# Two modulated attention layers, each followed by routed expert feed-forwards

A Trainium2 kernel in Tile, and a series of changes to it. Each change is traced through the code, then its result is given.

The first modulation rows come from `w_ada` products on the TensorE, and the normalised input is transposed by matmuls and split into `hh` and `hl`, a high and a low float32r part that `mm3` multiplies with equally split weight granules. `gemm` applies each granule to `hh` and `hl` in two halves of 512 columns through PSUM tiles of tag `mm`, and the sliding, gating and pair routines turn the results into the branch outputs. A router then picks two of 32 experts per row, `picks` and `route_in` build the slot tables, and `moe` gathers rows, runs `unit` on 32 rows at a time and scatters the products. Rows beyond the fixed capacities are handled by a loop under `tc.If(n > 0)`. Generated semaphores order the engines, slot counts per tag limit the tiles in flight, and `later` adds hand-written ordering edges.

## The inputs

The reference program's inputs, by name, type and shape:

~~~text
x: float32 [1, 1024, 1024]
c: float32 [1, 1024]
positions: int32 [1, 1024]
rel_bias: float32 [32, 8]
w_ada: float32 [1, 1024, 6144]
b_ada: float32 [1, 6144]
norm1_g: float32 [1, 1024]
w_in: float32 [1, 1024, 3840]
sinks: float32 [1, 8]
gm_ln_g: float32 [1, 512]
gm_ln_b: float32 [1, 512]
gm_w_s: float32 [1, 4, 128, 128]
gm_b_s: float32 [1, 4, 128]
p_a: float32 [1, 512, 1024]
p_b: float32 [1, 512, 1024]
w_o: float32 [1, 1024, 1024]
norm2_g: float32 [1, 1024]
w_router_g: float32 [1, 1024, 4]
b_router_g: float32 [1, 4]
w_router_e: float32 [1, 1024, 32]
b_router_e: float32 [1, 32]
w_gate: float32 [1, 32, 1024, 512]
w_up: float32 [1, 32, 1024, 512]
w_down: float32 [1, 32, 512, 1024]
final_g: float32 [1024]
c_2: float32 [1, 1024]
w_ada_2: float32 [1, 1024, 6144]
b_ada_2: float32 [1, 6144]
g_mix_2: float32 [1, 1024]
w_in_2: float32 [1, 1024, 3072]
g_dil_out_2: float32 [1, 512]
g_sb_out_2: float32 [1, 512]
w_out_2: float32 [1, 1024, 1024]
g_ffn_2: float32 [1, 1024]
w_group_2: float32 [1, 1024, 4]
w_expert_2: float32 [1, 1024, 32]
w_gate_2: float32 [1, 32, 1024, 512]
w_up_2: float32 [1, 32, 1024, 512]
w_down_2: float32 [1, 32, 512, 1024]
g_final_2: float32 [1024]
~~~

## The kernel

This version passes the check below. Parts that the changes do not touch are left out, as marked.

~~~python
from contextlib import ExitStack
from itertools import chain
import concourse.bass as bass
import concourse.tile as tile
from concourse import mybir
from concourse.masks import make_identity
FT = mybir.dt.float32
FR = mybir.dt.float32r
HF = mybir.dt.float16
I32 = mybir.dt.int32
AF = mybir.ActivationFunctionType
OP = mybir.AluOpType
AX = mybir.AxisListType
PSUM = bass.MemoryType.PSUM
P = 128
T = 1024
D = 1024
NB = T // P
KD = D // P
NE = 32
FE = 512
EPS = 1e-6
NEG = -1e30
U = 32
PRE, NPRE = 15, 3
CAPS = {1: (8, 7, 7, 5, 5, 4) + (3,) * 5 + (2,) * 10 + (1,) * 8 + (1, 2, 2),
        2: (7, 6, 5, 4) + (3,) * 6 + (2,) * 14 + (1,) * 5 + (1, 2, 2)}
NQ = max(-(-sum(c) // 4) for c in CAPS.values())
NOV = 48
FAR = 1 << 20
V_AT = 3
LATE = {1: (2, 3, 5), 2: (2, 3, 4, 5, 6, 7)}
def bcast(ap, n=P):
    return bass.AP(tensor=ap.tensor, offset=ap.offset, ap=[[0, n]] + [list(a) for a in ap.ap])
# ... lines 35 to 37 left out
FILL = {0: (1, 3, 5, 7), 1: (1, 3, 5, 7), 2: (1, 3, 5), 3: (1, 3, 5)}
class Shared:
    def __init__(self, kern, own, tags):
        self.kern, self.own, self.tags = kern, own, {t: [2 * i, 2 * i + 1] for i, t in enumerate(tags)}
    def tile(self, shape, dt, tag=None, name=None, bufs=1):
        if tag not in self.tags:
            return self.own.tile(shape, dt, tag=tag or name, name=name, bufs=bufs)
        at = self.tags[tag]
        at.reverse()
        return self.kern.held(at[1], shape, dt, name)
class Kern:
    def __init__(self, tc, ctx, a, out, scr, phases):
# ... lines 50 to 52 left out
        self.ident = cp.tile([P, P], FT, name="ident")
        make_identity(nc, self.ident)
        self.ones = cp.tile([P, P], FT, name="ones")
        nc.vector.memset(self.ones, 1.0)
        self.mhalf = cp.tile([P, 16], FT, name="mhalf")
# ... lines 58 to 64 left out
    def pool(self, name, bufs=1, psum=False, side=None):
        kw = {"space": PSUM} if psum else {}
        return self.tc.tile_pool(name=name, bufs=bufs, side=side, reuse_waits="tile", **kw)
    def held(self, i, shape, dt, name):
        return self.keep.tile(shape, dt, tag=f"k{i}", name=name, bufs=1)
    def later(self, op, first, why, sync=True):
        kind = mybir.DependencyClass.Sync if sync else mybir.DependencyClass.NoSync
        self.tc.add_manual_dep(op.ins, first.ins.name, mybir.DependencyInfo(kind, mybir.DependencyReason.DATA),
                               reason=why)
    def split(self, pool, src, shape, tag, bufs=None, eng=None):
        nc = self.nc
        kw = {} if bufs is None else {"bufs": bufs}
        hi = pool.tile(shape, FR, tag=tag + "h", name=tag + "h", **kw)
        lo = pool.tile(shape, FR, tag=tag + "l", name=tag + "l", **kw)
        nc.scalar.activation(hi, src, AF.Copy)
        (eng or nc.vector).tensor_sub(lo, src, hi.bitcast(FT))
        return hi, lo
    def mm3(self, ps, lh, ll, rh, rl, first, last):
        nc = self.nc
        o = nc.tensor.matmul(ps, lh, rh, start=first, stop=False)
# ... lines 85 to 87 left out
    def rstd(self, pool, ms, tag, bufs=None):
        kw = {} if bufs is None else {"bufs": bufs}
        r = pool.tile(list(ms.shape), FT, tag=tag, name=tag, **kw)
# ... lines 91 to 93 left out
    def ada_tile(self, which, p, bufs, r, h, i):
        wt = p.tile([P, 2, 512], FT, tag="wa", name="wa", bufs=bufs)
        self.last = self.nc.sync.dma_start(wt, self.a[f"w_ada{which}"][4 * r + i, :, 2 * h:2 * h + 2, :])
        return wt
    def ada_first(self, which, p, pp, n):
        nc = self.nc
        ws = [self.ada_tile(which, p, n, 0, *divmod(m, 4)) for m in range(n)]
        cs = p.tile([P, KD, 32], FT, name="cs32")
        nc.vector.memset(cs, 0.0)
        nc.vector.tensor_copy(cs[:, :, 0], self.cond(which))
        yield
        ps = pp.tile([P, 512], FT, tag="mm", name="mm", bufs=2)
        for h in range(4):
            for i in range(4):
                w = ws.pop(0) if ws else self.ada_tile(which, p, n, 0, h, i)
# ... lines 109 to 111 left out
        self.row0 = p.tile([P, 512], FT, name="row0")
# ... lines 113 to 116 left out
    def ada_rows(self, which, p, pp, rounds):
# ... lines 118 to 120 left out
        if 0 in rounds:
            self.row0 = p.tile([P, 512], FT, name="row0", bufs=1)
            nc.gpsimd.memset(self.row0, 0.0)
        for r in rounds:
            accs = []
            for i in range(4):
                acc = p.tile([P, 512], FT, name="acc", bufs=4)
                for h in range(4):
                    wt = p.tile([P, 2, 512], FT, name="wa", bufs=3)
# ... lines 130 to 138 left out
            ps = pp.tile([P, 512], FT, name="aps", bufs=1)
# ... lines 140 to 143 left out
    def mod_store(self, which, p, r, ps):
# ... lines 145 to 150 left out
        row = p.tile([P, 512], FT, tag="arow", name="arow", bufs=1)
        mod = self.scr(f"mod{which}", [12, 512])
        b = p.tile([P, 512], FT, tag="abias", name="abias", bufs=1)
        g = p.tile([P, 512], FT, tag="again", name="again", bufs=1)
# ... lines 155 to 162 left out
    def mod_cols0(self, which, pp, tag, bufs):
        nc = self.nc
        ps = pp.tile([P, 512], FT, tag=tag, name="mfps", bufs=bufs)
# ... lines 166 to 169 left out
    def mod_first(self, which, sums):
        nc, cp = self.nc, self.cp
        ab = cp.tile([P, 2, KD], FT, name=f"ab{which}_0")
        bg = cp.tile([P, 3, KD], FT, name=f"bg{which}")
# ... lines 174 to 179 left out
    def cond(self, which):
        nc = self.nc
        if which not in self.cs:
            c = self.cp.tile([P, KD], FT, name=f"c{which}")
            nc.scalar.dma_start(c, self.a[f"c{which}"])
            self.cs[which] = self.cp.tile([P, KD], FT, name=f"cs{which}")
            nc.scalar.activation(self.cs[which], c, AF.Silu)
        return self.cs[which]
    def route_constants(self):
        nc, cp = self.nc, self.cp
        G = nc.gpsimd
        rk = self.rk = {}
        def iota(name, shape, pattern, base, cm=0, dt=FT):
            rk[name] = cp.tile(shape, dt, name="rk_" + name)
            G.iota(rk[name], pattern=pattern, base=base, channel_multiplier=cm, allow_small_or_imprecise_dtypes=True)
        def upper(name, n, dt):
            t = rk[name] = cp.tile([n, n], dt, name="rk_" + name)
            G.memset(t, 1.0)
            if name != "one":
                G.affine_select(t, t, pattern=[[1, n]], base=-1, channel_multiplier=-1, compare_op=OP.is_ge, fill=0.0)
        iota("it", [NE, NOV], [[1, NOV]], 0)
        iota("ith", [P, P], [[1, P]], 0, 0, HF)
        iota("down", [P, 8], [[-1, 8]], 8)
        iota("er", [NE, NE], [[-1, NE]], NE - 1)
        iota("kp", [NE, NPRE], [[-1, NPRE]], -1)
        iota("ec", [NE, 1], [[0, 1]], 0, 1)
        iota("val", [P, 2 * NB], [[P, 2 * NB]], 1, 1)
        t = rk["first"] = cp.tile([P, 2 * NPRE], FT, name="rk_first")
        first, caps = slots_of(1)
        for i in range(NPRE):
            G.memset(t[:, i:i + 1], float(first[NE - NPRE + i] + 1))
            G.memset(t[:, NPRE + i:NPRE + i + 1], float(caps[NE - NPRE + i]))
        upper("tri", P, HF)
        upper("one", P, HF)
        upper("t32", NE, FT)
    def mod_cols(self, which, pp, tag, j):
        nc, cp = self.nc, self.cp
        mod = self.scr(f"mod{which}", [12, 512])
        ab = cp.tile([P, 2, KD], FT, name=f"ab{which}_{j}")
        m = cp.tile([16, P], FT, name="mcm")
        nc.scalar.dma_start(m, mod[2 * j:2 * j + 4, :].rearrange("a (b p) -> (a b) p", p=P))
        ps = pp.tile([P, 512], FT, tag=tag, name="mcps")
# ... lines 222 to 225 left out
    def mod_row(self, pool, which, j, name, after=None, t=None):
        t = pool.tile([P, D], FT, name=name) if t is None else t
# ... lines 228 to 232 left out
    def gemm(self, pp, w, x, evac, halves=(0, 1), after=None):
        for half in halves:
            s = slice(half * 512, half * 512 + 512)
            ps = pp.tile([P, 512], FT, tag="mm", name="mm", bufs=2)
            for k in range(KD):
                o = self.mm3(ps, w[0][:, k, :], w[1][:, k, :], x[0][:, k, s], x[1][:, k, s], k == 0, k == KD - 1)
                if k == 0 and after is not None:
                    self.later(o, after, "evenly among the scores", False)
            evac(half, ps)
    def granule(self, pool, src, bufs=2, after=None, eng=None):
        raw = pool.tile([P, KD, P], FT, tag="graw", name="graw", bufs=2)
        self.load = self.nc.sync.dma_start(raw, src)
        if after is not None:
            self.later(self.load, after, "urgent loads first", False)
        return self.split(pool, raw, [P, KD, P], "g", bufs, eng if after is None else self.nc.gpsimd)
    def put_q(self, qs, half, ps):
        nc = self.nc
        s = slice(half * 512, half * 512 + 512)
        for h in range(2):
            a, o = slice(64 * h, 64 * h + 64), slice(64 - 64 * h, 128 - 64 * h)
            nc.scalar.activation(qs[h][a, s], ps[a], AF.Copy, scale=0.125)
            nc.vector.scalar_tensor_tensor(qs[h][o, s], ps[a], 0.125, qs[h][a, s].bitcast(FT),
                                           op0=OP.mult, op1=OP.subtract)
    def put_k(self, kh, kl, half, ps, after=None):
        nc = self.nc
        s = slice(half * 512, half * 512 + 512)
        for h in range(2):
            a, o = slice(64 * h, 64 * h + 64), slice(64 - 64 * h, 128 - 64 * h)
            nc.scalar.activation(kh[h][a, s], ps[a], AF.Copy)
            nc.vector.tensor_sub(kl[h][a, s], ps[a], kh[h][a, s].bitcast(FT))
            for t in (kh, kl):
                copy = nc.gpsimd.tensor_copy(t[h][o, s], t[h][a, s])
                if after is not None:
                    self.later(copy, after, "norm first", False)
    def put_v(self, pool, pp, vt, half, ps):
        nc = self.nc
        v = pool.tile([P, 512], FT, name="vT", bufs=1)
        nc.scalar.activation(v, ps, AF.Copy)
        pt = pp.tile([P, 4, P], FT, tag="tp", name="tp", bufs=2)
        for i in range(4):
            nc.tensor.transpose(pt[:, i, :], v[:, i * P:(i + 1) * P], self.ident)
        nc.vector.tensor_copy(vt[:, 4 * half:4 * half + 4, :], pt)
    def scores(self, pp, qs, kh, kl, qb):
# ... lines 276 to 279 left out
        for c0, c1 in cuts:
            sc = pp.tile([P, 512], FT, tag="sc", name="sc", bufs=3)
# ... lines 282 to 287 left out
    def t5_flag(self, ahead):
        nc, tc, a = self.nc, self.tc, self.a
        flag = self.cp.tile([1, 2], I32, name="t5flag")
        with self.pool("t5f") as p, self.pool("t5fps", 1, psum=True) as pp:
            n = 93
            pos = p.tile([n, 2, 11], I32, name="pos")
# ... lines 294 to 296 left out
            df = p.tile([n, 11], I32, name="df")
            nc.gpsimd.tensor_tensor(df, pos[:, 1], pos[:, 0], op=OP.subtract)
            ne = p.tile([n, 11], FT, name="ne")
            nc.vector.tensor_scalar(ne, df, 1.0, None, op0=OP.not_equal)
            fl = p.tile([n, 1], FT, name="fl")
            nc.vector.tensor_reduce(fl, ne, axis=AX.X, op=OP.max)
            ps = pp.tile([P, 512], FT, name="ps")
# ... lines 304 to 309 left out
    def t5_loads(self, p):
        nc, a = self.nc, self.a
        rb = p.tile([NE + 1, 8], FT, name="rb")
        nc.vector.memset(rb[NE:], 1.0)
        nc.scalar.dma_start(rb[:NE], a["rel_bias"])
        oh = p.tile([NE + 1, 384], FT, name="oh")
# ... lines 316 to 318 left out
    def t5_rows(self, p, pp, rb, oh, rows):
        nc = self.nc
        for h in range(8):
            rr = p.tile([NE + 1, P], FT, name="rr", bufs=2)
            nc.vector.tensor_copy(rr, rb[:, h:h + 1].to_broadcast([NE + 1, P]))
            ps = pp.tile([P, 512], FT, tag="mm", name="mm", bufs=2)
            nc.tensor.matmul(ps[:, :384], rr, oh, start=True, stop=True)
            nc.vector.tensor_copy(rows[h], ps[:, :384])
    def t5_tables(self, rows, after):
        nc = self.nc
        tall = self.scr("t5all", [9, 4, P, 2, 256])
        flat = self.scr("t5flat", [8, P, 384])
        for h, row in enumerate(rows):
            self.later(nc.sync.dma_start(flat[h], row), after, "urgent loads first")
        for h in range(8):
            skew = bass.AP(tensor=flat.tensor, offset=flat.offset + h * P * 384 + 127, ap=[[383, P], [1, 256]])
            nc.sync.dma_start(tall[0, h % 4, :, h // 4, :], skew)
        return tall
    def t5_general(self, tall):
        nc, tc, a = self.nc, self.tc, self.a
        with self.pool("tg") as p:
            rb = p.tile([P, NE, 8], FT, name="rb")
            nc.gpsimd.dma_start(rb, bcast(a["rel_bias"].rearrange("b h -> (b h)")).rearrange(
                "p (b h) -> p b h", h=8))
            for n in range(NB):
                q = p.tile([P, 1], I32, name="q", bufs=2)
                nc.gpsimd.dma_start(q, a["positions"][0, n * P:(n + 1) * P].rearrange("(p o) -> p o", o=1))
                k = p.tile([P, 256], I32, name="k", bufs=2)
# ... lines 347 to 349 left out
                d = p.tile([P, 256], I32, name="d", bufs=2)
                nc.gpsimd.tensor_tensor(d, q.to_broadcast([P, 256]), k, op=OP.subtract)
                f = p.tile([P, 256], FT, name="f", bufs=2)
                nc.vector.tensor_scalar(f, d, 0.0, 128.0, op0=OP.max, op1=OP.min)
                acc = p.tile([P, 8, 256], FT, name="acc", bufs=2)
                nc.vector.memset(acc, 0.0)
                ge = p.tile([P, 2, 256], FT, name="ge", bufs=1)
                nc.vector.memset(ge[:, 0, :], 1.0)
                oh = p.tile([P, 256], FT, name="oh", bufs=2)
                tm = p.tile([P, 8, 256], FT, name="tm", bufs=2)
# ... lines 360 to 375 left out
    def dense1(self):
# ... lines 377 to 382 left out
        hh = hp.tile([P, KD, T], FR, name="hh")
        hl = hp.tile([P, KD, T], FR, name="hl")
        tall = self.scr("t5all", [9, 4, P, 2, 256])
        with self.pool("ld") as lp:
            xs = {}
            first = self.ada_first(1, lp, gp, 8)
            def load(b):
                xs[b] = lp.tile([P, D], FT, name="x", bufs=4)
                nc.sync.dma_start(xs[b], a["x"][b * P:(b + 1) * P, :])
            def ahead():
                self.cond(1)
                self.t5 = self.t5_loads(lp)
                for b in range(4):
                    load(b)
                next(first)
            flag = self.t5_flag(ahead)
            with self.pool("ln1") as p, self.pool("ln1ps", 1, psum=True) as pp:
                rows = [p.tile([P, 384], FT, name=f"row{h}") for h in range(8)]
                xT = p.tile([P, KD, T], FT, name="xT")
                self.t5_rows(p, gp, *self.t5, rows)
                for b in range(4):
                    self.norm_raw(p, pp, xs[b], b, xT)
                for b in range(4, NB):
                    load(b)
                for b in range(4, NB):
                    self.norm_raw(p, pp, xs[b], b, xT)
                ab = next(first)
                for half in range(2):
                    self.modulate(p, xT, ab, hh, hl, half)
                ws = [self.granule(wp, a["w_in1"][8]), self.granule(wp, a["w_in1"][9], after=self.last)]
                self.t5_tables(rows, self.load)
            self.route_constants()
        yap = st["ya"].enter_context(self.pool("ya"))
        ya = [yap.tile([P, 4, T], FR, name=f"ya{j}") for j in range(2)]
        vp = st["v"].enter_context(self.pool("gv", side="right"))
        v = vp.tile([P, NB, 512], FT, name="v")
# ... lines 419 to 421 left out
        yb = [ybp.tile([P, 4, T], FR, name=f"yb{j}") for j in range(2)]
# ... lines 423 to 426 left out
        with self.pool("mg") as p, self.pool("mgps", 1, psum=True) as pp:
            todo = [self.ada_rows(1, p, pp, [1, 2]), self.ada_rows(2, p, pp, [1, 2, 0])]
            sg, pw = {}, {}
            def step():
                if todo and next(todo[0], 1):
                    todo.pop(0)
            def gates(j):
                for i in range(2):
                    t = sg[i, j] = p.tile([P, T], FT, name="sg", bufs=4)
                    w = self.granule(wp, a["w_in1"][14 + 8 * i + j])
                    def evac(half, ps, t=t):
                        nc.scalar.activation(t[:, half * 512:half * 512 + 512], ps, AF.Sigmoid)
                    self.gemm(gp, w, (hh, hl), evac)
                    step()
            def weights(j):
                raw = wp.tile([P, KD, P], FT, tag="graw", name="graw", bufs=2)
                nc.sync.dma_start(raw, a["w_ab"][j].rearrange("p i k n -> p (i k) n"))
                pw[j] = self.split(wp, raw, [P, KD, P], "g", 2)
            def merge(j, half, last=False):
                s = slice(half * 512, half * 512 + 512)
                m = p.tile([P, 512], FT, name="m", bufs=2)
                for i, yy in enumerate((ya, yb)):
                    po = gp.tile([P, 512], FT, tag="mm", name="mm", bufs=2)
# ... lines 450 to 477 left out
            for j in range(KD):
                self.load_out(p.tile([P, 2, 512], FT, name="wa", bufs=3), wo[j // 4], a["w_o"][j * P:(j + 1) * P], j % 4)
            self.ab2 = self.mod_cols0(2, pp, "aps", 1)
            done = {}
            g1 = self.mod_row(p, 1, 2, "g1", t=p.tile([P, 2, 512], FT, name="wa", bufs=3).rearrange("p k n -> p (k n)"))
            for b in (2, 3):
                t = slice(b * P, (b + 1) * P)
                raw = p.tile([P, 4, P], FT, tag="acc", name="mraw", bufs=4)
# ... lines 486 to 488 left out
                m = [p.tile([P, 4, P], FR, tag="acc", name=f"m{n}", bufs=4) for n in "hl"]
                y = [p.tile([P, 512], FT, tag="m", name="y", bufs=2) for i in range(2)]
                ps = [gp.tile([P, 512], FT, tag="mm", name="mm", bufs=2) for i in range(2)]
# ... lines 492 to 496 left out
    def out_weights(self):
        t = self.exU.tile([P, 2, 4, D], FR, tag="gu", name="wo", bufs=2)
        return t[:, 0], t[:, 1]
    def load_out(self, raw, wo, w, k, scale=None):
        nc = self.nc
        raw = raw.rearrange("p k n -> p (k n)")
# ... lines 503 to 509 left out
    def sliding(self, wp, gp, up, ws, hh, hl, ya, flag, tall, v):
        nc, tc, a = self.nc, self.tc, self.a
        with self.pool("sl") as p, self.pool("slps", 2, psum=True) as pp:
            sk8 = p.tile([P, 8], FT, name="sk8")
            nc.scalar.dma_start(sk8, bcast(a["sinks"]))
            sk = sk8.rearrange("p (j c) -> p c j", j=2)
            kh = [p.tile([P, T], FR, name=f"kh{j}") for j in range(2)]
            kl = [p.tile([P, T], FR, name=f"kl{j}") for j in range(2)]
            vt = p.tile([P, NB, P], FT, name="vt")
            head = self.last
            puts = (lambda half, ps: self.put_k(kh, kl, half, ps), lambda half, ps: self.put_v(p, pp, vt, half, ps))
            for halves in ((0,), (1,)):
                for w, put in zip(ws, puts):
                    self.gemm(gp, w, (hh, hl), put, halves)
            def queries(c):
                q = qs[c] = [p.tile([P, T], FR, name=f"qs{j}", bufs=2) for j in range(2)]
                w = self.granule(wp, a["w_in1"][10 + c], after=None if c else head)
                for half in range(2):
                    yield lambda after: self.gemm(gp, w, (hh, hl), lambda h, ps: self.put_q(q, h, ps), (half,), after)
            def gates(n):
                w = self.granule(wp, a["w_in1"][n])
                def evac(half, ps):
                    g = up.tile([P, 512], FT, tag="u", name="gv", bufs=4)
                    nc.scalar.activation(g, ps, AF.Copy)
                    pt = pp.tile([P, 4, P], FT, tag="tp", name="tp")
                    for i in range(4):
                        nc.tensor.transpose(pt[:, i, :], g[:, i * P:(i + 1) * P], self.ident)
                    nc.vector.tensor_copy(v[:, 4 * half:4 * half + 4, n * P:(n + 1) * P], pt)
                for half in range(2):
                    yield lambda after: self.gemm(gp, w, (hh, hl), evac, (half,), after)
            qs = {}
            for step in queries(0):
                step(None)
            fill = chain(*(queries(n // 2 + 1) if n % 2 == 0 and n < 6 else gates(n // 2 if n < 6 else n - 3)
                           for n in range(7)))
            todo = next(fill)
            for c in range(4):
                for n in range(NB):
                    bt = p.tile([P, 2, 256], FT, name="bt", bufs=2)
# ... lines 549 to 551 left out
                    ps = pp.tile([P, 2, 256], FT, tag="sc", name="sc", bufs=3)
                    s = p.tile([P, 2, 256], FT, name="s", bufs=4)
                    st = p.tile([P, 6, 2], FT, name="st", bufs=3)
# ... lines 555 to 571 left out
                    pt = pp.tile([P, 2, 2, P], FT, tag="tp", name="tp")
# ... lines 573 to 576 left out
                    pT = p.tile([P, 2, 2, P], FT, name="pT", bufs=2)
                    nc.scalar.activation(pT[:, :, :m], pt[:, :, :m], AF.Copy)
                    po = pp.tile([P, P], FT, tag="po", name="po", bufs=1)
# ... lines 580 to 591 left out
    def gating(self, wp, gp, p, hh, hl, v, yb):
        nc, tc, a = self.nc, self.tc, self.a
        with self.pool("gtps", 2, psum=True) as pp:
            lg = p.tile([P, 4], FT, name="lg")
            nc.scalar.dma_start(lg, a["gm_ln_g"])
            lb = p.tile([P, 4], FT, name="lb")
            nc.scalar.dma_start(lb, a["gm_ln_b"])
            bs = p.tile([P, 4, P], FT, name="bs")
            nc.scalar.dma_start(bs, bcast(a["gm_b_s"].rearrange("g t -> (g t)")).rearrange(
                "p (g t) -> p g t", g=4))
            ws = p.tile([P, 4, P], FT, name="ws")
# ... lines 603 to 605 left out
            pr = pp.tile([P, 4, P], FT, tag="po", name="pr")
# ... lines 607 to 609 left out
            for b in range(NB):
                o = nc.scalar.activation(v[:, b, :], v[:, b, :], AF.Gelu_apprx_tanh)
                self.later(o, self.exp, "one table after the other", False)
                st = p.tile([P, 6], FT, name="st", bufs=2)
                nc.vector.bn_stats(st, v[:, b, :])
                mv = p.tile([P, 2], FT, name="mv", bufs=2)
# ... lines 616 to 618 left out
                po = pp.tile([P, 4, P], FT, tag="po", name="po")
# ... lines 620 to 624 left out
            for j in range(4):
                def evac(half, ps, j=j):
                    s = slice(half * 512, half * 512 + 512)
                    u = p.tile([P, 512], FT, name="u", bufs=4)
# ... lines 629 to 636 left out
                else:
                    self.gemm(gp, self.granule(wp, a["w_in1"][4 + j]), (hh, hl), evac)
    def block(self, m, ys, pss, raw, wo, g1, rs, out, src, add):
        nc = self.nc
        nc.scalar.activation(m[0], raw, AF.Copy)
# ... lines 642 to 651 left out
    def out_proj(self, which, mT, wo, x, rs, done=()):
# ... lines 653 to 658 left out
        hold = pd.tile([P, 4, D], FT, tag="dn", name="hold", bufs=1)
        fore = pa.tile([P, 8, 4, P], FT, tag="dn", name="fore", bufs=1)
        first = []
        xs = self.xs = dict(done)
        with self.pool("oin") as pi, self.pool("o") as p, self.pool("ops", 2, psum=True) as pp:
            hs = [p.tile([P, D], FT, name=f"rh{i}") for i in range(2)]
            blk, early = {}, []
            def rows(b):
                return hold[:, b] if b < 2 else self.held(b - 2, [P, D], FT, "xn")
            def load(b, part):
                if part == 0 and b < 2:
                    raw = fore[:, b]
                else:
                    raw = pi.tile([P, 4, P], FT, name="mraw", bufs=2)
                t = slice(b * P, (b + 1) * P)
                blk[b] = nc.sync.dma_start(raw, mT[4 * part:4 * part + 4, :, t].rearrange("k p t -> p k t"))
                return raw
            def block(b, raw, wo, add):
                m = [pi.tile([P, 4, P], FR, name=f"m{n}", bufs=2) for n in "hl"]
                y = [pi.tile([P, 512], FT, name="y", bufs=2) for i in range(2)]
                ps = [pp.tile([P, 512], FT, tag="mm", name="mm", bufs=3) for i in range(2)]
# ... lines 680 to 699 left out
            else:
                raws = {}
                def loads(b):
                    raws[b] = load(b, 0)
                    xs[b] = rows(b)
# ... lines 705 to 730 left out
        rows = [(p.tile([P, D], FT, name=f"xg{i}"), p.tile([P, D], FT, name=f"yq{i}")) for i in range(2)]
# ... lines 732 to 734 left out
        g2 = p.tile([P, 2 * P], FT, name="g2")
# ... lines 736 to 738 left out
        self.exps = ring.enter_context(self.pool(f"exps{which}", psum=True))
        self.route(rt)
        self.rt.update(ring=rows, g2=g2, pool=p)
        self.moe(which, first)
        ring.close()
    def load_expert(self, which, e, n, d=None):
        nc = self.nc
        pa, pu, pd = self.rings
        own = n % 3 == 0
        gu = (pa if own else pu).tile([P, 2, KD, FE], FT, tag="gu", name="gu", bufs=1 if own else 2)
        dn = (pa if own else pd[n % 3 - 1 if d is None else d]).tile([P, 4, D], FT, tag="dn", name="dn", bufs=1)
        at = lambda n: self.a[f"{n}{which}"][bass.ds(e, 1) if not isinstance(e, int) else slice(e, e + 1)]
        cuts = 2 if n == NE - 1 else 1
        self.loads = []
        for m, names in ((KD // cuts, (("w_gate", gu[:, 0]), ("w_up", gu[:, 1]))), (4 // cuts, (("w_down", dn),))):
            for k in range(0, m * cuts, m):
                for name, t in names:
                    src = at(name).rearrange("o (p k) f -> p (o k) f", p=P)
                    self.loads.append(nc.sync.dma_start(t[:, k:k + m], src[:, k:k + m]))
        return gu, dn
    def moe(self, which, first):
        nc, tc = self.nc, self.tc
        V = nc.vector
        rt = self.rt
        y = self.scr(f"y{which}", [2 * T, D])
        caps = CAPS[which]
        puts = []
        pp = self.exps
        with self.pool(f"ex{which}") as p:
            ring, g2 = rt["ring"], rt["g2"]
            def unit(w, xg, yq, i):
                gu, dn = w
                o = slice(U * i, U * i + U)
                xT = rt["pool"].tile([P, KD, U], FT, name="xT", bufs=3)
                for q in range(4):
                    turn = V.transpose(out=xT[32 * q:32 * q + 32].rearrange("p k t -> p (k t)"),
                                       in_=xg[o, 256 * q:256 * q + 256])
                ps = pp.tile([P, 2, P], FT, name="ps", bufs=3)
                for k in range(KD):
                    for q in range(4):
                        mm = nc.tensor.matmul(ps[32 * q:32 * q + 32], xT[:, k, :], gu[:, :, k, q * P:(q + 1) * P],
                                              start=(k == 0), stop=(k == KD - 1))
                sg = p.tile([P, P], FT, name="sg", bufs=2)
                nc.scalar.activation(sg, ps[:, 0, :], AF.Silu)
                hm = p.tile([P, 4, U], FT, name="hm", bufs=2)
                V.tensor_mul(hm, sg.rearrange("p (j b) -> p b j", b=4), ps[:, 1, :].rearrange("p (j b) -> p b j", b=4))
                hT = p.tile([P, 4, U], FT, name="hT", bufs=2)
                V.transpose(out=hT.rearrange("p b t -> p (b t)"), in_=hm.rearrange("p b t -> p (b t)"))
                py = pp.tile([P, 2 * P], FT, name="py", bufs=3)
                for k in range(4):
                    for q in range(4):
                        nc.tensor.matmul(py[32 * q:32 * q + 32], hT[:, k, :], dn[:, k, 256 * q:256 * q + 256],
                                         start=(k == 0), stop=(k == 3))
                for q in range(4):
                    r = slice(32 * q, 32 * q + 32)
                    V.tensor_mul(yq[o, 256 * q:256 * q + 256], py[r], g2[r])
                return turn, mm
            def gather(xg, col):
                return nc.gpsimd.indirect_dma_start(
                    out=xg, out_offset=None, in_=rt["hp"], in_offset=bass.IndirectOffsetOnAxis(ap=col, axis=0),
                    bounds_check=T - 1, oob_is_err=False)
# ... lines 800 to 804 left out
            for n, r in enumerate(PROC[which]):
# ... lines 806 to 810 left out
                for i in range(caps[r]):
                    qd, u = divmod(t, 4)
                    xg, yq = ring[qd % 2]
                    if u == 0:
                        g = gather(xg, rt["gx"][:, qd:qd + 1] if qd else rt["g0"])
                        if qd == 0:
                            self.later(self.loads[2], g, "first rows first")
                    done = unit(w, xg, yq, u)
                    if t == 0:
                        for o, a in zip(rt["spill"], done):
# ... lines 821 to 828 left out
            with tc.If(n > 0):
                gx = p.tile([P, NOV], I32, name="gxo")
                sx = p.tile([P, NOV], I32, name="sxo")
                self.slot_table(p, pp, rt["over"], NOV, gx, sx)
                ix = p.tile([P, 2], I32, name="ix")
                with tc.For_i(0, n, 1) as i:
                    e = nc.sync.value_load(rt["more"][0:1, bass.ds(i + 1, 1)], min_val=0, max_val=NE - 1)
                    V.tensor_copy(ix[:, 0:1], gx[:, bass.ds(i, 1)])
                    V.tensor_copy(ix[:, 1:2], sx[:, bass.ds(i, 1)])
                    w = self.load_expert(which, e, *((2, 0) if which == 1 else (0,)))
                    gather(ring[0][0], ix[:, 0:1])
                    for u in range(4):
                        unit(w, ring[0][0], ring[0][1], u)
                    scatter(ring[0][1], ix[:, 1:2])
    def router_setup(self, p, pp, which, after, tmp, more):
# ... lines 844 to 848 left out
        rt["w"] = p.tile([P, KD, 36], FT, name="rwa")
        for t, j in ((rt["w"], 0), (wb, 1)):
            nc.vector.tensor_mul(t, wr, ab[:, j, :].unsqueeze(2).to_broadcast([P, KD, 36]))
        rt["bias"] = p.tile([P, 36], FT, name="rbias")
        pl = pp.tile([P, 512], FT, tag="lg", name="lg", bufs=1)
# ... lines 854 to 861 left out
        B = self.mod_row(p, which, 3, "rB0", after, tmp)
        rt["B"] = p.tile([P, D], FT, name="rB")
        nc.vector.tensor_copy(rt["B"].rearrange("p (q b j) -> p q b j", q=4, b=8),
                              B.rearrange("p (q j b) -> p q b j", q=4, b=8))
        rt["ranks"] = self.rings[0].tile([NE, 2, NE], FT, name="ranks")
        nc.scalar.dma_start(rt["ranks"], bcast(self.a[f"ranks{which}"].rearrange("a b -> (a b)"), NE).rearrange(
            "p (a b) -> p a b", a=2))
        rt["L"] = self.rings[0].tile([P, NB, 36], FT, name="rL")
        rt["d"] = self.rings[0].tile([P, NB, 4], FT, name="rd")
        rt["m2"] = self.rings[0].tile([P, NB], FT, name="rm2")
        rt["M"] = self.rings[0].tile([P, 3, NB, NE], HF, name="rM")
        rt["hp"] = self.scr(f"hp{which}", [T, D])
        rt["xT"] = p.tile([P, KD, P], FT, name="rxT")
        return rt
    def router_block(self, p, pp, rt, b, xn, h):
        nc = self.nc
        last = b == NB - 1
        ms = p.tile([P, 2], FT, name="rms", bufs=2)
        for i in range(2):
            s = slice(512 * i, 512 * i + 512)
            sq = pp.tile([P, 512], FT, tag="sq", name="sq", bufs=1)
# ... lines 883 to 886 left out
        rs = p.tile([P, 1], FT, name="rrs", bufs=2)
# ... lines 888 to 890 left out
        for g in range(2):
            ps = pp.tile([P, 4, P], FT, tag="tp", name="tp")
# ... lines 893 to 899 left out
        pl = pp.tile([P, 512], FT, tag="lg", name="lg", bufs=1)
# ... lines 901 to 906 left out
        else:
            nc.vector.scalar_tensor_tensor(h, h, rs, rt["B"], op0=OP.mult, op1=OP.add)
        rt["put"] = nc.sync.dma_start(rt["hp"][b * P:(b + 1) * P, :], h)
        for lo, hi in ((0, NB - 3), (NB - 3, NB)):
            if b == hi - 1:
                self.picks(p, rt, lo, hi)
    def picks(self, p, rt, lo, hi):
        V = self.nc.vector
        n = hi - lo
        L, down = rt["L"][:, lo:hi], self.rk["down"]
        f = lambda shape, name: p.tile(shape, FT, name=f"q{lo}_" + name)
        B3 = lambda t, m: t.unsqueeze(2).to_broadcast([P, n, m])
        def first(d, m, name):
            c, t, o = f([P, n, m], name + "c"), f([P, n], name + "m"), f([P, n, m], name + "o")
            V.scalar_tensor_tensor(c, d, 0.0, down[:, None, :m].to_broadcast([P, n, m]), op0=OP.is_equal, op1=OP.mult)
            V.tensor_reduce(t, c, axis=AX.X, op=OP.max)
            V.tensor_tensor(o, c, B3(t, m), op=OP.is_equal)
            return o
        mx = f([P, n], "mx")
        V.tensor_reduce(mx, L[:, :, 0:4], axis=AX.X, op=OP.max)
        d = rt["d"][:, lo:hi]
        V.tensor_sub(d, L[:, :, 0:4], B3(mx, 4))
        og = first(d, 4, "g").unsqueeze(3).to_broadcast([P, n, 4, 8])
        pr = f([P, n, 4, 8], "pr")
        V.tensor_mul(pr, L[:, :, 4:36].rearrange("p b (g i) -> p b g i", g=4), og)
        sel = f([P, n, 8], "sel")
        V.tensor_reduce(sel, pr.rearrange("p b g i -> p b i g"), axis=AX.X, op=OP.add)
        V.tensor_reduce(mx, sel, axis=AX.X, op=OP.max)
        V.tensor_sub(sel, sel, B3(mx, 8))
        o1 = first(sel, 8, "a")
        V.scalar_tensor_tensor(sel, o1, NEG, sel, op0=OP.mult, op1=OP.add)
        m2 = rt["m2"][:, lo:hi]
        V.tensor_reduce(m2, sel, axis=AX.X, op=OP.max)
        V.tensor_sub(sel, sel, B3(m2, 8))
        o2 = first(sel, 8, "b")
        M = rt["M"][:, :, lo:hi]
        for k, o in enumerate((o1, o2)):
            V.tensor_mul(M[:, k].rearrange("p b (g i) -> p b g i", g=4), og,
                         o.unsqueeze(2).to_broadcast([P, n, 4, 8]))
        V.tensor_add(M[:, 2], M[:, 0], M[:, 1])
    def route(self, rt):
        with self.pool("rt") as p:
            self.route_in(p, self.exps, rt)
    def route_in(self, p, pp, rt):
        nc, cp, which = self.nc, self.cp, rt["which"]
        V = nc.vector
        f = lambda shape, name, dt=FT: p.tile(shape, dt, name="q_" + name)
# ... lines 954 to 956 left out
        d, m2, M = rt["d"], rt["m2"], rt["M"]
        pc = pp.tile([P, 2 * P], FT, tag="py", name="pc", bufs=3)
        for b in range(NB):
            nc.tensor.matmul(pc[:, :NE], one, M[:, 2, b, :], start=(b == 0), stop=(b == NB - 1))
        pre = pp.tile([P, NB, NE], FT, tag="py", name="pre", bufs=3)
        nc.tensor.matmul(pre, tri, M[:, 2], start=True, stop=False)
        for b in range(NB - 1):
            n = NB - 1 - b
# ... lines 965 to 977 left out
        g0 = cp.tile([P, 1], I32, name="g0")
        s0 = cp.tile([P, 1], I32, name="s0")
# ... lines 980 to 992 left out
        pb = pp.tile([P, 3, NE], FT, tag="py", name="pb", bufs=3)
        nc.tensor.matmul(pb[:, :2], self.ones[:NE, :], dg, start=True, stop=True)
        po = pp.tile([P, 512], FT, tag="po", name="po", bufs=1)
        nc.tensor.matmul(po[0:1, :NE], ec, X, start=True, stop=True)
        order = cp.tile([1, NE], I32, name="order")
        V.tensor_copy(order, po[0:1, :NE])
# ... lines 999 to 1008 left out
        gx = cp.tile([P, NQ], I32, name="gx")
        sx = cp.tile([P, NQ], I32, name="sx")
# ... lines 1011 to 1016 left out
        wts = cp.tile([P, NB, 2], FT, name="wts")
# ... lines 1018 to 1031 left out
        pk = pp.tile([P, 512], FT, tag="po", name="pk", bufs=1)
# ... lines 1033 to 1040 left out
        more = cp.tile([1, 1 + NOV], I32, name="more")
# ... lines 1042 to 1050 left out
        over = cp.tile([P, 2 * NB], FT, name="over")
# ... lines 1052 to 1054 left out
    def slot_table(self, p, pp, sl, n, gx, sx, add=0.0):
        nc = self.nc
        V = nc.vector
        f = lambda shape, name, dt=FT: p.tile(shape, dt, name=f"t{'' if name == 'Bq' else n}_{name}")
# ... lines 1059 to 1065 left out
        A = f([P, 2 * NB, n], "A", HF)
# ... lines 1067 to 1073 left out
        pt = pp.tile([P, 512], FT, tag="tp", name="pt", bufs=1)
# ... lines 1075 to 1082 left out
    def combine(self, p, pp, which, b, xt):
# ... lines 1084 to 1086 left out
        for k in range(2):
            ys = p.tile([P, D], FT, name="cy", bufs=6)
# ... lines 1089 to 1091 left out
    def reload(self, p, which):
        for b in range(2):
            self.xs[b] = p.tile([P, D], FT, name=f"cx{b}")
            self.nc.sync.dma_start(self.xs[b], self.scr(f"xa{which}", [T, D])[b * P:(b + 1) * P, :])
    def rms(self, p, pp, x, tag):
        ms = p.tile([P, 1], FT, name=tag + "ms", bufs=3)
        sq = pp.tile([P, D], FT, tag="sq", name="sq", bufs=1)
        self.nc.scalar.activation(sq, x, AF.Square, scale=1.0 / 32, accum_out=ms)
        return self.rstd(p, ms, tag + "rs", 3)
    def dense2(self):
# ... lines 1102 to 1109 left out
        hh = hp.tile([P, KD, T], FR, name="hh")
        hl = hp.tile([P, KD, T], FR, name="hl")
        ab = self.ab2
        ws = [self.granule(wp, a["w_in2"][j], 3, eng=nc.gpsimd) for j in (1, 0)]
        with self.pool("ln2") as p, self.pool("ln2ps", 1, psum=True) as pp:
            p.tile([P, 4, 2 * P], FT, name="ht", bufs=1)
            fg = p.tile([P, D], FT, name="fg")
            nc.sync.dma_start(fg, bcast(a["final_g"]))
            self.reload(p, 1)
            for b in range(NB):
                xt = self.xs[b]
                rs = self.combine(p, pp, 1, b, xt)
                nc.vector.scalar_tensor_tensor(xt, xt, rs, fg, op0=OP.mult, op1=OP.mult)
                self.norm_T(p, pp, xt, self.rms(p, pp, xt, "n"), b, ab, hh, hl)
                if b == V_AT:
                    ws.append(self.granule(wp, a["w_in2"][2], 3, self.yload))
            for b in range(NB):
                self.later(nc.sync.dma_start(x2[b * P:(b + 1) * P, :], self.xs[b]), self.yload, "x", False)
        raw = lambda: wp.tile([P, KD, P], FT, tag="graw", name="graw", bufs=2)
        jobs = [(k, i) for k in range(2) for i in range(4)]
        ss = self.cp.tile([P, 2, NB], FT, name="ss")
        rs = [None, None]
        p = st["a"].enter_context(self.pool("at"))
        pp = st["a"].enter_context(self.pool("atps", 1, psum=True))
        held = self.pair_qkv(qp, pp, wp, gp, hh, hl, *jobs[0], self.root, ws)
        for n, (kind, i) in enumerate(jobs):
# ... lines 1136 to 1142 left out
            if n + 2 == len(jobs):
                st["h"].close()
                go = self.cp.tile([P, KD], FT, name="go")
# ... lines 1146 to 1158 left out
    def half_out(self, wp, qp, gp, oT, wo, x, xp, rs):
        nc = self.nc
        g1 = qp.tile([P, D], FT, tag="qs0", name="g1", bufs=1)
        nc.scalar.dma_start(g1, bcast(self.scr("mod2", [12, 512])[4:6, :].rearrange("a b -> (a b)")))
        xs = [qp.tile([P, D], FT, tag=t, name="xs", bufs=1) for t in ("qs1", "kh0", "kh1", "kl0")]
        ys = qp.tile([P, 2, 512], FT, tag="kl1", name="ys", bufs=1)
        for c in range(4):
            raw = wp.tile([P, KD, P], FT, tag="graw", name="graw", bufs=2).rearrange("p k n -> p (k n)").rearrange(
# ... lines 1167 to 1169 left out
            for d in range(2):
# ... lines 1171 to 1174 left out
                for half in range(2):
                    s = slice(half * 512, half * 512 + 512)
                    ps = gp.tile([P, 512], FT, tag="mm", name="mm", bufs=2)
# ... lines 1178 to 1184 left out
    def pair_qkv(self, p, pp, wp, gp, hh, hl, kind, i, after=None, ws=None):
        a = self.a
        g0 = 12 * kind + 3 * i
        if i % 2:
            new = lambda n, name: self.held(n, [P, T], FR, name)
        else:
            new = lambda n, name: p.tile([P, T], FR, name=name, bufs=1)
        qs, kh, kl = ([new(2 * n + j, f"{m}{j}") for j in range(2)] for n, m in enumerate(("qs", "kh", "kl")))
        vt = p.tile([P, NB, P], FT, name="vt", bufs=2)
        ws = ws or [self.granule(wp, a["w_in2"][g0 + j], 3) for j in (1, 0, 2)]
        puts = (lambda half, ps: self.put_k(kh, kl, half, ps, after),
                lambda half, ps: self.put_q(qs, half, ps),
                lambda half, ps: self.put_v(wp, pp, vt, half, ps))
        for halves in ((0,), (1,)):
            for w, put in zip(ws, puts):
                self.gemm(gp, w, (hh, hl), put, halves)
        return qs, kh, kl, vt
    def pair(self, p, pp, held, kind, i, o_dram, ss):
        nc, tc, a = self.nc, self.tc, self.a
        V = nc.vector
        qs, kh, kl, vt = held
        oT = p.tile([P, T], FT, name="oT", bufs=1)
        if kind == 0:
            tb = []
            for j in range(2):
                t = p.tile([P, T], FT, tag="u", name="tb", bufs=4)
                nc.sync.dma_start(t, a["dil"][2 * i + j])
                tb.append(t)
        for qb in range(NB):
            n = (qb + 1) * P
            po = pp.tile([P, P], FT, tag="po", name="po", bufs=1)
            pTs = []
            for j in range(2):
                parts = self.scores(pp, qs[j], kh[j], kl[j], qb)
                s = p.tile([P, T + 1], FT, name="s", bufs=3)
                if kind == 0:
                    st = p.tile([P, 6], FT, name="st", bufs=3)
# ... lines 1222 to 1231 left out
                else:
                    be = p.tile([P, T], FT, tag="u", name="be", bufs=4)
# ... lines 1234 to 1237 left out
                    ke = p.tile([P, T], FT, tag="u", name="ke", bufs=4)
# ... lines 1239 to 1247 left out
                pT = p.tile([P, NB, P], FT, name="pT", bufs=4)
                for g in range((qb + 4) // 4):
                    pt = pp.tile([P, 4, P], FT, tag="tp", name="tp", bufs=2)
# ... lines 1251 to 1264 left out
        sq = p.tile([P, T + 1], FT, tag="s", name="sq", bufs=3)
        nc.scalar.activation(sq[:, :T], oT, AF.Square)
        pq = pp.tile([P, 256], FT, tag="po", name="pq", bufs=1)
# ... lines 1268 to 1270 left out
        if i == 0:
            self.sums = p.tile([P, 256], FT, name="sums", bufs=1)
# ... lines 1273 to 1275 left out
        if i == 3:
            pc = pp.tile([P, P], FT, tag="po", name="pc", bufs=1)
# ... lines 1278 to 1282 left out
    def norm_raw(self, p, pp, x, b, xT):
        nc = self.nc
        dg = p.tile([P, P], FT, name="dg", bufs=2)
        nc.vector.tensor_scalar(dg, self.ident, self.rms(p, pp, x, "n"), None, op0=OP.mult)
        for g in range(2):
            ps = pp.tile([P, 4, P], FT, tag="nT", name="nT", bufs=4)
            for i in range(4):
                k = 4 * g + i
                nc.tensor.matmul(ps[:, i], x[:, k * P:(k + 1) * P], dg, start=True, stop=True)
            o = xT[:, 4 * g:4 * g + 4, b * P:(b + 1) * P]
            if g:
                nc.vector.tensor_copy(o, ps)
            else:
                nc.scalar.activation(o, ps, AF.Copy)
    def modulate(self, p, xT, ab, hh, hl, half):
        nc = self.nc
        s = slice(half * 512, half * 512 + 512)
        for k in range(KD):
            A, B = ab[:, 0, k:k + 1], ab[:, 1, k:k + 1]
            nc.scalar.activation(hh[:, k, s], xT[:, k, s], AF.Identity, bias=B, scale=A)
            nc.vector.tensor_scalar(xT[:, k, s], xT[:, k, s], A, B, op0=OP.mult, op1=OP.add)
            nc.vector.tensor_sub(hl[:, k, s], xT[:, k, s], hh[:, k, s].bitcast(FT))
    def norm_T(self, p, pp, x, rs, b, ab, hh, hl, bufs=1):
        nc = self.nc
        dg = p.tile([P, P], FT, name="dg", bufs=2)
        nc.vector.tensor_scalar(dg, self.ident, rs, None, op0=OP.mult)
        if b % 2 == 0:
            self.nT = [pp.tile([P, 4, 2, P], FT, tag="nT", name="nT", bufs=2) for g in range(2)]
        for k in range(KD):
            nc.tensor.matmul(self.nT[k // 4][:, k % 4, b % 2], x[:, k * P:(k + 1) * P], dg, start=True, stop=True)
        if b % 2 == 1:
            t = slice((b - 1) * P, (b + 1) * P)
            for g in range(2):
                ht = p.tile([P, 4, 2 * P], FT, name="ht", bufs=bufs)
# ... lines 1317 to 1323 left out
    def finish(self):
        nc, tc, a = self.nc, self.tc, self.a
        with self.pool("fin", side="right") as p, self.pool("finps", 1, psum=True) as pp:
            p.tile([P, D], FT, name="cy", bufs=6)
            fg = p.tile([P, D], FT, name="fg")
# ... lines 1329 to 1352 left out
PROC = {w: order_of(c) for w, c in CAPS.items()}
# ... lines 1354 to 1405 left out
def build(tc, aps, out, phases=("d1", "m1", "d2", "m2"), given=None):
    nc = tc.nc
    scratch = dict(given or {})
    def scr(name, shape):
        if name not in scratch:
            scratch[name] = nc.dram_tensor("s_" + name, shape, FT, kind="Internal").ap()
        return scratch[name]
    with ExitStack() as ctx:
        return Kern(tc, ctx, aps, out, scr, phases)
def kernel(**inputs):
# ... lines 1416 to 1420 left out
    for name, v in arrays_of(inputs).items():
        arrays[f"in_{name}_dram"] = v
        aps[name] = nc.dram_tensor(f"in_{name}_dram", v.shape, mybir.dt.from_np(v.dtype), kind="ExternalInput").ap()
    out = nc.dram_tensor("out_0_dram", (T, D), FT, kind="ExternalOutput").ap()
# ... lines 1425 to 1429 left out
~~~

## The check

Each version is built for the chip and then run in the instruction-level simulator with its race detector on. The run must end, and the outputs must be finite and agree with the reference within bounds. A version can fail by a data race (a PSUM bank conflict among them), a semaphore race, a deadlock, NaN or inf, wrong values, a read of memory that it has not written, or a refusal by the build. The simulator fills memory that was never written with NaN and refuses most reads of bytes that still belong to an earlier tile. Tile gives a tile its slot at its first write; tiles of one tag take their slots in the order in which the code first writes them, while other ready work may be reordered; a deadlock over slots is found when the kernel is built.

## Change 1, to the kernel above

~~~diff
--- before.py
+++ after.py
@@ -104,8 +104,11 @@
         yield
         ps = pp.tile([P, 512], FT, tag="mm", name="mm", bufs=2)
         for h in range(4):
+            if 4 * h == n:
+                ws = [self.ada_tile(which, p, n, 0, *divmod(m, 4)) for m in range(n, 16)]
+                yield
             for i in range(4):
-                w = ws.pop(0) if ws else self.ada_tile(which, p, n, 0, h, i)
+                w = ws.pop(0)
                 for k in range(2):
                     nc.tensor.matmul(ps[32 * i:32 * i + 32, :], cs[:, 2 * h + k, :], w[:, k, :],
                                      start=(h + k == 0), stop=(h == 3 and k == 1))
@@ -388,7 +391,7 @@
             first = self.ada_first(1, lp, gp, 8)
             def load(b):
                 xs[b] = lp.tile([P, D], FT, name="x", bufs=4)
-                nc.sync.dma_start(xs[b], a["x"][b * P:(b + 1) * P, :])
+                return nc.sync.dma_start(xs[b], a["x"][b * P:(b + 1) * P, :])
             def ahead():
                 self.cond(1)
                 self.t5 = self.t5_loads(lp)
@@ -399,17 +402,18 @@
             with self.pool("ln1") as p, self.pool("ln1ps", 1, psum=True) as pp:
                 rows = [p.tile([P, 384], FT, name=f"row{h}") for h in range(8)]
                 xT = p.tile([P, KD, T], FT, name="xT")
+                next(first)
                 self.t5_rows(p, gp, *self.t5, rows)
                 for b in range(4):
                     self.norm_raw(p, pp, xs[b], b, xT)
+                ab = next(first)
+                ws = [self.granule(wp, a["w_in1"][8]), self.granule(wp, a["w_in1"][9], after=self.last)]
                 for b in range(4, NB):
-                    load(b)
+                    self.later(load(b), self.last, "modulation first", False)
+                self.modulate(p, xT, ab, hh, hl, 0)
                 for b in range(4, NB):
                     self.norm_raw(p, pp, xs[b], b, xT)
-                ab = next(first)
-                for half in range(2):
-                    self.modulate(p, xT, ab, hh, hl, half)
-                ws = [self.granule(wp, a["w_in1"][8]), self.granule(wp, a["w_in1"][9], after=self.last)]
+                self.modulate(p, xT, ab, hh, hl, 1)
                 self.t5_tables(rows, self.load)
             self.route_constants()
         yap = st["ya"].enter_context(self.pool("ya"))
~~~

The change splits `ada_first` with a second `yield`, requests the remaining eight `wa` tiles together, and moves the granules and the first `modulate` ahead of the last four `norm_raw` calls. Two things are to be checked: whether the `mm` accumulator held open across `t5_rows` keeps its slot and partial sums, and whether `modulate` on half 0 touches only `xT` columns that are already final.

`ps` in `ada_first` and the eight `ps` tiles of `t5_rows` come from `gp` under tag `mm` with `bufs=2`. With `n` = 8 the added `yield` falls at `h` = 2, so the accumulator keeps one slot while the table tiles use the other in turn, each copied into `rows[h]` straight after its matmul. A [P, 512] fp32 tile fills one 2 KiB bank, and the Trainium skill's page "PSUM — Partial Sum Buffer" limits what a starting matmul clears to its own bank. The partial sums therefore survive, and `h` = 2 and 3 add to them. The eight late `wa` tiles wait only for matmuls coded before them, and 8 + 8 tiles meet 16 calls of `ws.pop(0)`.

`self.modulate(p, xT, ab, hh, hl, 0)` reads and rewrites columns 0 to 511 of `xT`. `norm_raw` writes `b * P:(b + 1) * P`, so blocks 0 to 3, coded earlier, fill exactly these columns, and blocks 4 to 7 write 512 to 1023. Half 0 is final when it is read, and half 1 follows block 7.

Verdict: it passes the check.

Result: the version passed the check.

## Change 2, on top of change 1

~~~diff
--- before.py
+++ after.py
@@ -410,10 +410,10 @@
                 ws = [self.granule(wp, a["w_in1"][8]), self.granule(wp, a["w_in1"][9], after=self.last)]
                 for b in range(4, NB):
                     self.later(load(b), self.last, "modulation first", False)
-                self.modulate(p, xT, ab, hh, hl, 0)
                 for b in range(4, NB):
                     self.norm_raw(p, pp, xs[b], b, xT)
-                self.modulate(p, xT, ab, hh, hl, 1)
+                for half in range(2):
+                    self.modulate(p, xT, ab, hh, hl, half)
                 self.t5_tables(rows, self.load)
             self.route_constants()
         yap = st["ya"].enter_context(self.pool("ya"))
@@ -522,9 +522,6 @@
             vt = p.tile([P, NB, P], FT, name="vt")
             head = self.last
             puts = (lambda half, ps: self.put_k(kh, kl, half, ps), lambda half, ps: self.put_v(p, pp, vt, half, ps))
-            for halves in ((0,), (1,)):
-                for w, put in zip(ws, puts):
-                    self.gemm(gp, w, (hh, hl), put, halves)
             def queries(c):
                 q = qs[c] = [p.tile([P, T], FR, name=f"qs{j}", bufs=2) for j in range(2)]
                 w = self.granule(wp, a["w_in1"][10 + c], after=None if c else head)
@@ -542,7 +539,9 @@
                 for half in range(2):
                     yield lambda after: self.gemm(gp, w, (hh, hl), evac, (half,), after)
             qs = {}
-            for step in queries(0):
+            for half, step in enumerate(queries(0)):
+                for w, put in zip(ws, puts):
+                    self.gemm(gp, w, (hh, hl), put, (half,))
                 step(None)
             fill = chain(*(queries(n // 2 + 1) if n % 2 == 0 and n < 6 else gates(n // 2 if n < 6 else n - 3)
                            for n in range(7)))
~~~

The change runs both `modulate` halves after all `norm_raw` calls and interleaves the key and value `gemm` calls with the steps of `queries(0)`, half by half. Two things are to be checked: whether the granule of `queries(0)` can obtain its `gh` and `gl` slots while `ws` still has readers to come, and whether the `mm` tiles can be first written in the new order.

`enumerate(queries(0))` runs the generator up to its first `yield`, so the granule of `a["w_in1"][10 + c]` is coded ahead of every key and value `gemm`. `granule` asks for `bufs=2`, and `Shared` likewise lists two places per tag, `[2 * i, 2 * i + 1]`. The two granules in `ws` fill both `gh` places and both `gl` places. Each is read by `self.gemm(gp, w, (hh, hl), put, (half,))` at half 0 and again at half 1, which is coded after the first `step(None)`. The query `gh` therefore gets a place only once a half 1 `gemm` of `ws` has read its weights.

The `mm` tiles stand in the order key 0, value 0, query 0, key 1, value 1, query 1. Query 0 is first written by `nc.tensor.matmul(ps, lh, rh, start=first, stop=False)`, where `lh` is the query `gh`. One tag is first written in code order, so key 1 and value 1 stay behind query 0 even with an `mm` slot free. Query 0 waits for `gh`, `gh` for key 1, and key 1 for query 0: a deadlock.

Verdict: it deadlocks.

Result: the version deadlocked.

~~~text
DeadlockException: Deadlock detected!
Tile graw_2209 (needed by I-2210, InstDMACopy from kernel.py::247) is waiting for a slot of tag 'k0' of pool 'keep' (bufs=1); all of that tag's slots are held by graw_1811.
Tile gh_1813 (needed by I-1815, InstActivation from kernel.py::79) is waiting for a slot of tag 'k2' of pool 'keep' (bufs=1); all of that tag's slots are held by gh_1590.
Tile graw_2423 (needed by I-2424, InstDMACopy from kernel.py::247) is waiting for a slot of tag 'k1' of pool 'keep' (bufs=1); all of that tag's slots are held by graw_2009.
Tile gh_2011 (needed by I-2013, InstActivation from kernel.py::79) is waiting for a slot of tag 'k3' of pool 'keep' (bufs=1); all of that tag's slots are held by gh_1596.
[cut]
~~~

## Change 3, to the kernel above

~~~diff
--- before.py
+++ after.py
@@ -28,7 +28,6 @@
 NQ = max(-(-sum(c) // 4) for c in CAPS.values())
 NOV = 48
 FAR = 1 << 20
-V_AT = 3
 LATE = {1: (2, 3, 5), 2: (2, 3, 4, 5, 6, 7)}
 def bcast(ap, n=P):
     return bass.AP(tensor=ap.tensor, offset=ap.offset, ap=[[0, n]] + [list(a) for a in ap.ap])
@@ -746,7 +745,7 @@
         pa, pu, pd = self.rings
         own = n % 3 == 0
         gu = (pa if own else pu).tile([P, 2, KD, FE], FT, tag="gu", name="gu", bufs=1 if own else 2)
-        dn = (pa if own else pd[n % 3 - 1 if d is None else d]).tile([P, 4, D], FT, tag="dn", name="dn", bufs=1)
+        dn = (pa if own else pd[n % 3 - 1]).tile([P, 4, D], FT, tag="dn", name="dn", bufs=1)
         at = lambda n: self.a[f"{n}{which}"][bass.ds(e, 1) if not isinstance(e, int) else slice(e, e + 1)]
         cuts = 2 if n == NE - 1 else 1
         self.loads = []
@@ -812,9 +811,7 @@
                     qd, u = divmod(t, 4)
                     xg, yq = ring[qd % 2]
                     if u == 0:
-                        g = gather(xg, rt["gx"][:, qd:qd + 1] if qd else rt["g0"])
-                        if qd == 0:
-                            self.later(self.loads[2], g, "first rows first")
+                        gather(xg, rt["gx"][:, qd:qd + 1] if qd else rt["g0"])
                     done = unit(w, xg, yq, u)
                     if t == 0:
                         for o, a in zip(rt["spill"], done):
@@ -835,7 +832,7 @@
                     e = nc.sync.value_load(rt["more"][0:1, bass.ds(i + 1, 1)], min_val=0, max_val=NE - 1)
                     V.tensor_copy(ix[:, 0:1], gx[:, bass.ds(i, 1)])
                     V.tensor_copy(ix[:, 1:2], sx[:, bass.ds(i, 1)])
-                    w = self.load_expert(which, e, *((2, 0) if which == 1 else (0,)))
+                    w = self.load_expert(which, e, 0)
                     gather(ring[0][0], ix[:, 0:1])
                     for u in range(4):
                         unit(w, ring[0][0], ring[0][1], u)
@@ -907,9 +904,8 @@
         else:
             nc.vector.scalar_tensor_tensor(h, h, rs, rt["B"], op0=OP.mult, op1=OP.add)
         rt["put"] = nc.sync.dma_start(rt["hp"][b * P:(b + 1) * P, :], h)
-        for lo, hi in ((0, NB - 3), (NB - 3, NB)):
-            if b == hi - 1:
-                self.picks(p, rt, lo, hi)
+        if b == NB - 4:
+            self.picks(p, rt, 0, NB - 4 + 1)
     def picks(self, p, rt, lo, hi):
         V = self.nc.vector
         n = hi - lo
@@ -954,6 +950,7 @@
         it, er, kp, ec, tri, one, t32 = (self.rk[n] for n in ("it", "er", "kp", "ec", "tri", "one", "t32"))
         rc = rt["ranks"]
         i32 = self.ident[:NE, :NE]
+        self.picks(p, rt, NB - 4 + 1, NB)
         d, m2, M = rt["d"], rt["m2"], rt["M"]
         pc = pp.tile([P, 2 * P], FT, tag="py", name="pc", bufs=3)
         for b in range(NB):
@@ -1110,9 +1107,7 @@
         hh = hp.tile([P, KD, T], FR, name="hh")
         hl = hp.tile([P, KD, T], FR, name="hl")
         ab = self.ab2
-        ws = [self.granule(wp, a["w_in2"][j], 3, eng=nc.gpsimd) for j in (1, 0)]
         with self.pool("ln2") as p, self.pool("ln2ps", 1, psum=True) as pp:
-            p.tile([P, 4, 2 * P], FT, name="ht", bufs=1)
             fg = p.tile([P, D], FT, name="fg")
             nc.sync.dma_start(fg, bcast(a["final_g"]))
             self.reload(p, 1)
@@ -1121,8 +1116,8 @@
                 rs = self.combine(p, pp, 1, b, xt)
                 nc.vector.scalar_tensor_tensor(xt, xt, rs, fg, op0=OP.mult, op1=OP.mult)
                 self.norm_T(p, pp, xt, self.rms(p, pp, xt, "n"), b, ab, hh, hl)
-                if b == V_AT:
-                    ws.append(self.granule(wp, a["w_in2"][2], 3, self.yload))
+                if b == 3:
+                    early = self.yload
             for b in range(NB):
                 self.later(nc.sync.dma_start(x2[b * P:(b + 1) * P, :], self.xs[b]), self.yload, "x", False)
         raw = lambda: wp.tile([P, KD, P], FT, tag="graw", name="graw", bufs=2)
@@ -1131,7 +1126,7 @@
         rs = [None, None]
         p = st["a"].enter_context(self.pool("at"))
         pp = st["a"].enter_context(self.pool("atps", 1, psum=True))
-        held = self.pair_qkv(qp, pp, wp, gp, hh, hl, *jobs[0], self.root, ws)
+        held = self.pair_qkv(qp, pp, wp, gp, hh, hl, *jobs[0], (early, self.root))
         for n, (kind, i) in enumerate(jobs):
             nxt = None
             self.pair(p, pp, held, kind, i, oT[4 * kind + i], ss)
@@ -1182,7 +1177,7 @@
                     nc.vector.scalar_tensor_tensor(y, ps, rs[:, b:b + 1], g1[:, s], op0=OP.mult, op1=OP.mult)
                     nc.gpsimd.tensor_add(xt[:, s], xt[:, s], y)
                 nc.gpsimd.dma_start(xp[t, :], xt)
-    def pair_qkv(self, p, pp, wp, gp, hh, hl, kind, i, after=None, ws=None):
+    def pair_qkv(self, p, pp, wp, gp, hh, hl, kind, i, after=None):
         a = self.a
         g0 = 12 * kind + 3 * i
         if i % 2:
@@ -1191,8 +1186,8 @@
             new = lambda n, name: p.tile([P, T], FR, name=name, bufs=1)
         qs, kh, kl = ([new(2 * n + j, f"{m}{j}") for j in range(2)] for n, m in enumerate(("qs", "kh", "kl")))
         vt = p.tile([P, NB, P], FT, name="vt", bufs=2)
-        ws = ws or [self.granule(wp, a["w_in2"][g0 + j], 3) for j in (1, 0, 2)]
-        puts = (lambda half, ps: self.put_k(kh, kl, half, ps, after),
+        ws = [self.granule(wp, a["w_in2"][g0 + j], 3, after and after[0]) for j in (1, 0, 2)]
+        puts = (lambda half, ps: self.put_k(kh, kl, half, ps, after and after[1]),
                 lambda half, ps: self.put_q(qs, half, ps),
                 lambda half, ps: self.put_v(wp, pp, vt, half, ps))
         for halves in ((0,), (1,)):
@@ -1324,7 +1319,6 @@
     def finish(self):
         nc, tc, a = self.nc, self.tc, self.a
         with self.pool("fin", side="right") as p, self.pool("finps", 1, psum=True) as pp:
-            p.tile([P, D], FT, name="cy", bufs=6)
             fg = p.tile([P, D], FT, name="fg")
             nc.sync.dma_start(fg, bcast(a["gfinal2"]))
             self.reload(p, 2)
~~~

The change moves the second `picks` into `route_in`, loads the first attention granules after `ln2`, drops the gather dependency and placeholder tiles, and always passes `0` to the overflow `load_expert`. Two things are to be checked: whether `M` is complete for the last three blocks before `pc` and `pre` read it, and whether the overflow load's `gu` and `dn` slots in `pa` are free of pending readers.

`NB` is 8, so `self.picks(p, rt, 0, NB - 4 + 1)` covers blocks 0 to 4 and the call now in `route_in` covers blocks 5 to 7. That call reads `rt["L"]` and writes `d`, `m2` and `M[:, :, lo:hi]` for its three blocks, with scratch tiles named `q5_` that collide with nothing named `q_`. It stands before the matmuls that read `M[:, 2, b, :]` and `M[:, 2]`, so their tracked dependencies wait for it and all eight blocks are present.

`n` = 0 makes `own` true, and the overflow load takes the single `gu` and `dn` slots of `pa`. The experts that held them are read by `unit` in the loop over `PROC[which]`, coded ahead of `with tc.If(n > 0)`; the new tiles are read by four `unit` calls in the same trip. Both slots are freed without later work. The dropped edge joined the `dn` load to the gather into `xg`, which share no bytes. The placeholder tiles were never written by those lines and so took no slot there. `early` is set in the `ln2` loop, coded before the granule loads that now follow it, so that edge closes no cycle.

Verdict: it passes the check.

Result: the version passed the check.
